# A change to a kernel

A Trainium2 kernel in Tile. Each change is traced through the code before it is run; then its result is given, and at the end why.

## The inputs

From the reference program:

~~~python
D_MODEL = 1024
BATCH = 1
SEQ = 1024
DEPTH = 1
N_MIXERS = 4
GROUP_WIDTH = D_MODEL // N_MIXERS
HEAD_DIM = 64
BLOCK = 128
N_META = 16
SWA_HEADS = GROUP_WIDTH // HEAD_DIM
SWA_KV_HEADS = SWA_HEADS // 2
SWA_GROUP = SWA_HEADS // SWA_KV_HEADS
SWA_WINDOW = 128
DIFF_HEADS = GROUP_WIDTH // HEAD_DIM
DIFF_V_DIM = HEAD_DIM
DIFF_QK_DIM = HEAD_DIM // 2
RWKV_HEADS = GROUP_WIDTH // HEAD_DIM
RWKV_HEAD_SIZE = HEAD_DIM
DECAY_LORA = 64
AAA_LORA = 64
GATE_LORA = 128
CONV_CH = GROUP_WIDTH
CONV_WIDTH = 31
CONV_NORM_GROUPS = 4
REL_BUCKETS = 32
REL_MAX_DIST = 128
N_EXPERTS = 16
N_EXPERT_GROUPS = 4
EXPERTS_PER_GROUP = N_EXPERTS // N_EXPERT_GROUPS
TOP_K = 2
EXPERT_FF = 512
ALPHA = (2 * DEPTH) ** 0.25
BETA = (8 * DEPTH) ** -0.25
SWA_IN = (SWA_HEADS + 2 * SWA_KV_HEADS) * HEAD_DIM
DIFF_IN = 2 * DIFF_HEADS * 2 * DIFF_QK_DIM + DIFF_HEADS * DIFF_V_DIM
RWKV_IN = 3 * GROUP_WIDTH + DECAY_LORA + AAA_LORA + GATE_LORA
CONV_IN = 2 * CONV_CH
NEG = -1e30
~~~

The reference program's inputs, by name, type and shape:

~~~text
x: float32 [1, 1024, 1024]
meta: float32 [16, 1024]
ln0_g: float32 [1024]
ln0_b: float32 [1024]
w_in: float32 [1, 1024, 2816]
swa_sinks: float32 [1, 4]
rel_bias: float32 [32, 8]
diff_lq1: float32 [1, 32]
diff_lk1: float32 [1, 32]
diff_lq2: float32 [1, 32]
diff_lk2: float32 [1, 32]
diff_subln_g: float32 [1, 64]
rwkv_mu: float32 [1, 1024]
rwkv_w0: float32 [1, 256]
rwkv_w2: float32 [1, 64, 256]
rwkv_a0: float32 [1, 256]
rwkv_a2: float32 [1, 64, 256]
rwkv_g2: float32 [1, 128, 256]
rwkv_kk: float32 [1, 256]
rwkv_ka: float32 [1, 256]
rwkv_rk: float32 [1, 4, 64]
rwkv_lnx_g: float32 [1, 256]
rwkv_lnx_b: float32 [1, 256]
conv_w: float32 [1, 31, 256]
conv_b: float32 [1, 256]
conv_gn_g: float32 [1, 256]
conv_gn_b: float32 [1, 256]
w_out: float32 [1, 1024, 1024]
ln1_g: float32 [1, 1024]
ln1_b: float32 [1, 1024]
router_w: float32 [1024, 16]
router_b: float32 [16]
exp_w1: float32 [1, 16, 1024, 512]
exp_w3: float32 [1, 16, 1024, 512]
exp_w2: float32 [1, 16, 512, 1024]
ln2_g: float32 [1, 1024]
ln2_b: float32 [1, 1024]
~~~

## The kernel

This version passes the check below. Parts that the changes do not touch are left out, as marked.

~~~python
import math
from contextlib import ExitStack
import numpy as np
import concourse.bass as bass
import concourse.tile as tile
from concourse import mybir
from concourse.bass import ds
F32 = mybir.dt.float32
F32R = mybir.dt.float32r
BF16 = mybir.dt.bfloat16
I32 = mybir.dt.int32
AF = mybir.ActivationFunctionType
# ... lines 13 to 16 left out
P = 128
D = 1024
KT = D // P
S = 1024
NB = S // P
M = 16
NT = S + M
C = 64
NCH = 17
PADF = NCH * C - NT
NTP = NCH * C
NE = 16
EO = [4 * g + e for e in range(4) for g in range(4)]
FF = 512
CAP = 1024
ALPHA = 2.0 ** 0.25
NEG = -1e30
LAM0 = 0.8 - 0.6 * math.exp(-0.3 * 0)
DEC = math.exp(-0.5)
CW = 31
NC_ = 12
RAWS = 8
START = 14
EARLY = 4
NQ = 2
FIRST = slice(0, 4 * NQ - 3, 4)
LATE = 1
NEW = 3
HEARLY = 3
PREL = ("DVE", "Pool") * 4
PRE = len(PREL)
BO = (4, 5, 6, 7, 0, 1, 2, 3)
LATER = 1.5
GROUPS = ((4, 5), (6, 7), (0, 1), (2, 3))
SPREAD = 56.0
RPOST = (9.6, 57)
# ... lines 53 to 61 stand in the diff
IXAT = 10
LATN = 0.2
TPA = 4
PRA = dict(p6=10, p0=11, p2=12, p4=13, e0=14, p1=15, p3=16, p5=17, e1=18, c0=19, c1=21, p7=23)
D1 = .25
D2 = .35
DEARLY = 4
POOLC = ()
CH3 = [(0, 400), (400, 384), (784, 256)]
ENGINES = [mybir.EngineType.PE, mybir.EngineType.DVE, mybir.EngineType.Activation, mybir.EngineType.Pool, mybir.EngineType.SP]
def _const_arrays():
    p = np.arange(P)
    ident = np.eye(P)
    bd = (p[:, None] // 64 == p[None, :] // 64).astype(float)
    tri = (p[:, None] < p[None, :]).astype(float)
    s, t = p[:, None] % 64, p[None, :] % 64
    gmask = np.where(p[None, :] < 64, s < t, s <= t).astype(float)
    tt, ss = p[:, None] % 64, np.arange(64)[None, :]
    lev = [((tt // b) % 2 == 1) & (ss // b == tt // b - 1) for b in (2, 4, 8, 16, 32)]
    lev0 = (tt % 2 == 0) & (ss == tt + 1)
    id64 = (tt == ss)
    key = np.broadcast_to(16.0 - np.arange(16), (P, 16))
    cols = [ident, key, bd, tri, gmask, lev0] + lev + [id64]
    c1 = np.concatenate([np.asarray(c, np.float32) for c in cols], axis=1)
    e = np.arange(384)
    dist = 255 - e
    n = np.maximum(dist, 0)
    lr = np.log(np.maximum(n, 1).astype(np.float32) / np.float32(16)) / np.float32(math.log(8.0))
    large = np.minimum(16 + (lr * 16).astype(np.int32), 31)
    bk = np.where(n < 16, n, large)
    oh = np.zeros((2, 33, 384), np.float32)
# ... lines 93 to 98 left out
class Slot:
    def __init__(self, ring):
        self.ring, self.users = ring, []
class Step:
    pass
class O:
    pass
class Steps:
    LAT = LATN
    def __init__(self, rings):
        self.bufs, self.taken, self.todo = rings, {r: [] for r in rings}, []
    def add(self, eng, cost, fn, deps=(), prio=0.0, take=(), use=()):
        s = Step()
        s.eng, s.cost, s.fn, s.prio, s.end = eng, cost, fn, prio, None
        s.deps = [d for d in deps if d is not None]
        s.take, s.n = list(take), len(self.todo)
        for r in list(take) + list(use):
            r.users.append(s)
        self.todo.append(s)
        return s
# ... lines 119 to 159 left out
        assert all(s.end is not None for s in self.todo)
# ... lines 161 to 163 left out
def build(tc, A, out, dbg=None, upto=99):
# ... lines 165 to 167 left out
    V, G, ACT, T, SY = nc.vector, nc.gpsimd, nc.scalar, nc.tensor, nc.sync
# ... lines 169 to 177 left out
    def bank(tag, bufs, name=None):
        return ps.tile([P, 512], F32, name=name or tag, tag=tag, bufs=bufs)
    c0_ = cp.tile([P, 144], F32, name="c0_")
    SY.dma_start(c0_, A["c_one"][:, 0:144])
    ident, key16 = c0_[:, 0:128], c0_[:, 128:144]
# ... lines 183 to 185 left out
    cq = su.enter_context(tc.tile_pool(name="consts2", bufs=1))
# ... lines 187 to 198 left out
    MXT = lambda k: MX[:, k] if k < 6 else CY[:, k - 6]
# ... lines 200 to 209 left out
    xp = st0.enter_context(tc.tile_pool(name="x", bufs=5))
# ... lines 211 to 215 left out
    sA = Steps(dict(tp=TPA, acc=8 - TPA, full=3, raw=2, wsp=2, uraw=2, ud=1, ab=1, st=5, **{f"sp{i}": 1 for i in range(6)}, **{f"u{i}": 1 for i in range(8)}))
    add = sA.add
    dve = lambda n: .06 + n / 960
    act = lambda n: .05 + n / 1200
    pol = lambda n: .05 + n * 2.25 / 1000
    apool = O()
# ... lines 222 to 273 left out
    def load_unit(cols, pr):
        w, sr, ss = O(), Slot("raw"), Slot("wsp")
# ... lines 276 to 281 left out
        def hi():
            w.h = wp.tile([P, KT, P], F32R, name="wh128", tag="wh128")
            w.l = wp.tile([P, KT, P], F32R, name="wl128", tag="wl128")
            ACT.activation(w.h, w.raw, AF.Copy)
        def lo():
            V.tensor_tensor(w.l, w.raw, w.h.bitcast(F32), op=ALU.subtract)
# ... lines 288 to 292 left out
    def block_x(j):
        n = M if j == 0 else P
        w, ss = O(), Slot("st")
# ... lines 296 to 298 left out
        def s1():
            w.st = xp.tile([P, 2, 6], F32, name="st")
            w.mv = xp.tile([P, 2], F32, name="mv")
            for q in range(2):
                V.bn_stats(w.st[:n, q], w.t[:n, q * 512:(q + 1) * 512])
            V.bn_aggr(w.mv[:n], w.st[:n])
        def s2():
            ACT.activation(stat[:n, j, 0:1], w.mv[:n, 1:2], AF.Sqrt, bias=eps5[:n])
        def s3():
            V.reciprocal(stat[:n, j, 0:1], stat[:n, j, 0:1])
            V.scalar_tensor_tensor(stat[:n, j, 1:2], w.mv[:n, 0:1], -1.0, stat[:n, j, 0:1], op0=ALU.mult, op1=ALU.mult)
        def s4():
            ACT.activation(w.t[:n], w.t[:n], AF.Identity, scale=stat[:n, j, 0:1], bias=stat[:n, j, 1:2])
# ... lines 312 to 314 left out
        a = add("ACT", .2, s2, [a], p, use=[ss])
        a = add("DVE", .25, s3, [a], p, use=[ss])
        w.done = add("ACT", act(1024), s4, [a], p)
# ... lines 318 to 328 left out
    for gi, js in enumerate((range(0, 4), range(4, 7), range(7, 9))):
        c0, wid = CH3[gi]
        for k in range(KT):
            def one(k=k, gi=gi, js=js, c0=c0, wid=wid):
                w, sl, sf = O(), Slot("tp"), Slot("full")
                def tr():
                    w.tp = bank("tp", TPA)
                    o = 0
                    for j in js:
                        t, m = x_ready[j].t, x_ready[j].n
                        T.transpose(w.tp[:, o:o + m], t[:m, k * P:(k + 1) * P], ident[:m, :m])
# ... lines 340 to 343 left out
                def h():
                    ACT.activation(hh[:, k, c0:c0 + wid], w.tp[:, :wid], AF.Identity, scale=g0[:, k:k + 1], bias=b0[:, k:k + 1])
                def l():
                    G.tensor_tensor(hl[:, k, c0:c0 + wid], w.full[:, :wid], hh[:, k, c0:c0 + wid].bitcast(F32), op=ALU.subtract)
# ... lines 348 to 352 left out
                ld_[gi, k] = add("Pool", pol(wid), l, [f, hd[gi, k]], p, use=[sf])
            one()
    xdone += ld_.values()
    SPARE = dict(u6=0, hc0=1, hc1=2, u7=3, w=1, a=2, wi=3, pc=4)
    CYF = CY.rearrange("p a b -> p (a b)")
    UNITS = dict(u0=0, u2=1, u4=2, kk=3, k2=3, nr=4, bon=4, pi=5, u1=6, u3=7, u5=1)
    def U(name):
        v = O()
# ... lines 361 to 368 left out
    def proj(w, pr, evac, late=False):
        out_ = []
        for ci, (c0, wid) in enumerate(CH3):
            v, sl, last = O(), Slot("acc"), None
# ... lines 373 to 376 left out
            for z in range(0, len(ks), step):
                def mm(v=v, z=z, c0=c0, wid=wid):
                    if z == 0:
                        v.acc = bank("acc", 8 - TPA)
                    for y, (k, kind) in enumerate(ks[z:z + step]):
                        for wt, x in (((w.h, hh), (w.l, hh)) if kind == 0 else ((w.h, hl),)):
                            T.matmul(v.acc[:, :wid], wt[:, k], x[:, k, c0:c0 + wid], start=(z + y == 0 and wt is w.h), stop=(z + y == len(ks) - 1))
                part = ks[z:z + step]
                n_ = sum(2 - kind for k, kind in part)
                last = add("PE", n_ * wid / 2400, mm, [(ld_ if kind else hd)[ci, k] for k, kind in part] + [w.hd, w.ld, last], pr + .01 * ci,
                           take=[sl] if z == 0 else [], use=[w.ss] + ([sl] if z else []))
            out_.append(evac(v, c0, wid, last, sl))
        return out_
    ut = {}
    def rwkv_proj(i, pr):
        w = units.pop(i) if i in units else load_unit([(R0 + i * P, P)], pr)
        r, e, u = O(), O(), U(f"u{i}")
        r.sl = Slot({TA[0]: "sp3", TA[1]: "sp4"}.get(i, "uraw"))
        sd = Slot("ud")
        def z0():
            r.t = spare[3 + TA.index(i)][:, :NT + 1] if i in TA[:2] else apool.up.tile([P, NT + 1], F32, name="uraw", bufs=2)
            G.memset(r.t[:, 0:1], 0.0)
        z_ = add("Pool", .05, z0, [] if i in TA[:2] else [apool.open], pr, take=[r.sl])
        def evac(v, c0, wid, last, sl):
            return add("ACT", act(wid), lambda: ACT.activation(r.t[:, 1 + c0:1 + c0 + wid], v.acc[:, :wid], AF.Copy), [last, z_], pr, use=[sl, r.sl])
        es = proj(w, pr, evac, i in TA[:2])
        def diff_():
            e.d = apool.up.tile([P, NT], F32, name="ud", bufs=1)
            G.tensor_tensor(e.d, r.t[:, 0:NT], r.t[:, 1:NT + 1], op=ALU.subtract)
            u.get()
            G.memset(u.t[:, :PADF], 0.0)
        def mix():
            V.scalar_tensor_tensor(u.t[:, PADF:], e.d, mu[:, i:i + 1], r.t[:, 1:NT + 1], op0=ALU.mult, op1=ALU.add)
        a = add("Pool", pol(NT), diff_, es + [apool.open], pr, take=[sd, u.sl], use=[r.sl])
        u.done = add("DVE", dve(NT), mix, [a, cb_], pr, use=[sd, u.sl, r.sl])
# ... lines 412 to 418 left out
    def rwkv_elem(ct, pr):
        wa, r, k, v = ut[6], ut[ct], ut[2 + ct], ut[4 + ct]
        w, a, wi, pc, pi, kk, nr, k2, bon = (U(n) for n in ("w", "a", "wi", "pc", "pi", "kk", "nr", "k2", "bon"))
        ab, sab = O(), Slot("ab")
# ... lines 423 to 425 left out
        E = el[ct] = O()
        def alloc(u, pad):
            def go():
                u.get()
                G.memset(u.t[:, :PADF], pad)
            return go
        w_ = add("Pool", .05, alloc(w, 1.0), after_("w"), pr, take=[w.sl])
        a_ = add("Pool", .05, alloc(a, 0.0), after_("a"), pr, take=[a.sl])
        wi_ = add("Pool", .05, alloc(wi, 1.0), after_("wi") + [units0], pr, take=[wi.sl])
        sg = {}
        for t, h0, b, z in ((w, 0, w0, w_), (a, 64, a0, a_)):
            sg[t] = []
            for c0, wid in CHN:
                sl, x = Slot("tp"), O()
                def mm(x=x, h0=h0, c0=c0, wid=wid):
                    x.acc = bank("tp", TPA)
                    T.matmul(x.acc[:, :wid], w2s[h0:h0 + 64, ct * P:(ct + 1) * P], wa.t[h0:h0 + 64, c0:c0 + wid], start=True, stop=True)
                def sig(x=x, t=t, b=b, c0=c0, wid=wid):
                    ACT.activation(t.t[:, c0:c0 + wid], x.acc[:, :wid], AF.Sigmoid, bias=b[:, ct:ct + 1])
                m_ = add("PE", wid * 4 / 2400, mm, [wa.ready, cb_, z], pr, take=[sl], use=used(wa))
                sg[t].append(add("ACT", act(wid), sig, [m_, z], pr, use=[sl] + used(t)))
        e1 = add("ACT", act(NT), lambda: ACT.activation(wi.t[:, PADF:], w.t[:, PADF:], AF.Exp, scale=DEC), sg[w] + sg[a] + [wi_], pr, use=used(w, wi))
        e2 = add("ACT", act(NT), lambda: ACT.activation(w.t[:, PADF:], w.t[:, PADF:], AF.Exp, scale=-DEC), [e1], pr, use=used(w))
# ... lines 449 to 459 left out
        s2 = add("DVE", dve(NTP) + .1, scan2, [e1] + d1last, pr, take=[pi.sl], use=used(wi))
        E.w = s1 = add("DVE", dve(NTP) + .2, scan1, [e2, s2, units0] + after_("pc"), pr, take=[pc.sl], use=used(w))
        def newton1():
            V.tensor_tensor(wi.t, pi.t, pc.t, op=ALU.mult)
        def newton2():
            V.scalar_tensor_tensor(pi.t, wi.t, 2.0, pi.t, op0=ALU.subtract, op1=ALU.mult)
        n1 = add("DVE", dve(NTP), newton1, [s1, s2], pr, use=used(pi, pc, wi))
        E.wi = n2 = add("DVE", dve(NTP), newton2, [n1], pr, use=used(pi, wi))
        def sq():
            kk.get()
            ACT.activation(kk.t, k.t, AF.Square, scale=kkv[:, ct:ct + 1])
        q_ = add("ACT", act(NTP), sq, [k.done, cb_] + after_("nk"), pr, take=[kk.sl], use=used(k))
        ns = []
        for z, (c0, wid) in enumerate(CHA):
            sl, x = Slot("tp"), O()
            def mm(x=x, c0=c0, wid=wid):
                x.acc = bank("tp", TPA)
                T.matmul(x.acc[:, :wid], bd, kk.t[:, c0:c0 + wid], start=True, stop=True)
            def mx_(x=x, c0=c0, wid=wid, z=z):
                if z == 0:
                    nr.get()
                V.tensor_scalar(nr.t[:, c0:c0 + wid], x.acc[:, :wid], 1e-24, None, op0=ALU.max)
            m_ = add("PE", wid * 4 / 2400, mm, [q_], pr, take=[sl], use=used(kk))
            ns.append(add("DVE", .15 + wid / 960, mx_, [m_] + ns[:1] + after_("bo"), pr, take=[nr.sl] if z == 0 else [], use=[sl] + (used(nr) if z else [])))
        l1 = add("ACT", act(NTP), lambda: ACT.activation(nr.t, nr.t, AF.Ln), ns, pr, use=used(nr))
        l2 = add("ACT", act(NTP), lambda: ACT.activation(nr.t, nr.t, AF.Exp, scale=-0.5), [l1], pr, use=used(nr))
# ... lines 486 to 494 left out
        def ar1():
            G.tensor_tensor(ab.t[:, :, 1, :], c3(r.t), c3(pc.t), op=ALU.mult)
        def ka_():
            G.tensor_tensor(k2.t, k2.t, a.t, op=ALU.mult)
# ... lines 499 to 502 left out
        def bk(h, own):
            q = slice(64 * h, 64 * h + 64)
# ... lines 505 to 507 left out
        E.pc = b1_ = add("Pool", pol(NTP), ar1, [b0_, r.done], pr, use=[sab] + used(r, pc))
        g1 = add("Pool", pol(NTP), ka_, [b0_] + sg[a], pr - .1, use=used(k2, a))
# ... lines 510 to 512 left out
        rk = add("Pool", pol(NTP), lambda: G.tensor_tensor(r.t, r.t, k.t, op=ALU.mult), [b1_, g3], pr, use=used(r, k))
        bo = []
        for q in range(2):
            sl, x = Slot("tp"), O()
            c0 = C + 512 * q
            def mm(x=x, c0=c0):
                x.acc = bank("tp", TPA)
                T.matmul(x.acc, bdr[:, ct], r.t[:, c0:c0 + 512], start=True, stop=True)
            def bm(x=x, c0=c0, q=q):
                if q == 0:
                    bon.get()
                V.tensor_tensor(bon.t[:, 512 * q:512 * q + 512], x.acc, v.t[:, c0:c0 + 512], op=ALU.mult)
            m_ = add("PE", .85, mm, [rk], pr, take=[sl], use=used(r))
# ... lines 526 to 531 left out
    def conv_proj(ct, pr):
        gs, hc = U("gs"), U(f"hc{ct}")
        prev = el[1]
        def ev1(v, c0, wid, last, sl):
            def go():
                if c0 == 0:
                    gs.get()
                ACT.activation(gs.t[:, c0:c0 + wid], v.acc[:, :wid], AF.Sigmoid)
            f = add("ACT", act(wid), go, [last] + gl[:1], pr, take=[gs.sl] if c0 == 0 else [], use=[sl] + ([gs.sl] if c0 else []))
# ... lines 541 to 546 left out
        def z0():
            hc.get()
            CV[ct] = hc.t
            G.memset(hc.t[:, :CW - 1], 0.0)
        z_ = add("Pool", .05, z0, [prev.w, prev.a, units0], pr, take=[hc.sl])
        def ev2(v, c0, wid, last, sl):
            return add("DVE", .15 + wid / 960, lambda: V.tensor_tensor(
                hc.t[:, CW - 1 + c0:CW - 1 + c0 + wid], v.acc[:, :wid], gs.t[:, c0:c0 + wid], op=ALU.mult), [last, z_] + es, pr + .5, use=[sl, gs.sl, hc.sl])
# ... lines 555 to 561 left out
    ls = cq.tile([P, 2], F32, name="ls")
    nlam = cq.tile([P, 1], F32, name="nlam")
    subg = cq.tile([P, 1], F32, name="subg")
    cnt = rp0.tile([P, NE], F32, name="cnt")
    table = dp.tile([NE * CAP, 2], I32, name="table")
# ... lines 567 to 585 left out
    def tb_neg():
# ... lines 587 to 590 left out
        V.tensor_reduce(ls, lp_, axis=AX.X, op=ALU.add)
        V.tensor_scalar(subg, subg, 1.0 - LAM0, None, op0=ALU.mult)
    def tb_lam():
        V.tensor_tensor(nlam, ls[:, 1:2], ls[:, 0:1], op=ALU.subtract)
        V.tensor_scalar(nlam, nlam, LAM0, None, op0=ALU.subtract)
    a = add("DVE", .7, tb_neg, [tl_], TB)
    lse = add("ACT", .2, lambda: ACT.activation(ls, ls, AF.Exp), [a], TB)
    add("DVE", .3, tb_lam, [lse], TB)
    tdone = []
    for w, (h0, h1) in enumerate(((0, 8), (8, 12))):
        def one(w=w, h0=h0, h1=h1):
            x, sl, sg = O(), Slot("tp"), Slot(f"sp{1 + w}")
            gb = spare[1 + w][:h1 - h0, :384]
            def mm():
                x.g = bank("tp", TPA)
                T.matmul(x.g[:h1 - h0, :384], relx[:, h0:h1], oh[:, w], start=True, stop=True)
            a = add("PE", .4, mm, [tl_], TB, take=[sl, sg], use=[scy])
            a = add("DVE", .5, lambda: V.tensor_scalar(gb, x.g[:h1 - h0, :384], -1.0, None, op0=ALU.mult), [a], TB, use=[sg, sl])
            tdone.append(add("SY", 4, lambda: SY.dma_start(skew[h0:h1], gb.unsqueeze(1).to_broadcast([h1 - h0, P, 384])), [a], TB, use=[sg]))
        one()
    def empty():
        G.memset(zt, 0)
        G.iota(zt[:, :, 0], pattern=[[1, P]], base=S, channel_multiplier=0)
# ... lines 614 to 662 left out
    bpl = st2.enter_context(tc.tile_pool(name="bias", bufs=1))
# ... lines 664 to 671 left out
    RINGS = dict(abv=3, gs=2, bz=2, X=3, Tt=2, um=2, lv=2, r=2, sp0=2, s1=3, pu=1, ca=1, cs=1, cp=1, cy=1,
# ... lines 673 to 675 left out
    st_ = Steps(RINGS)
# ... lines 677 to 693 left out
    pol = lambda n: .1 + n * 2.25 / 1000
    def project(cols, pr, evac):
        add = st_.add
# ... lines 697 to 713 left out
        for c0, wid in CH3:
            sa_ = Slot("acc")
            v = O()
            last = None
            for j in range(3):
# ... lines 719 to 724 left out
                last = add("PE", KT * wid / 2400, mm_, [h_, l_, last] if j == 2 else [h_, last], pr,
# ... lines 726 to 728 left out
    def qk_evac(i, scale):
        def go(v, sa_, last, c0, wid, pr):
            sh, sl = Slot("qhi"), Slot("qlo")
            def e1():
                v.hi = rt("qhi", [400], F32R)
                ACT.activation(v.hi[:, :wid], v.acc[:, :wid], AF.Copy, scale=scale)
            def e2():
                v.lo = rt("qlo", [400], F32R)
                V.scalar_tensor_tensor(v.lo[:, :wid], v.acc[:, :wid], scale, v.hi[:, :wid].bitcast(F32), op0=ALU.mult, op1=ALU.subtract)
            def e3():
                SY.dma_start(dqk[i, 0][:, c0:c0 + wid], v.hi[:, :wid].bitcast(F32))
                SY.dma_start(dqk[i, 1][:, c0:c0 + wid], v.lo[:, :wid].bitcast(F32))
            a = st_.add("ACT", act(wid), e1, [last], pr, take=[sh], use=[sa_])
            b = st_.add("DVE", dve(wid), e2, [a], pr, take=[sl], use=[sa_, sh])
            return [st_.add("SY", .2, e3, [b], pr, use=[sh, sl])]
        return go
    def v_evac(i):
        def go(v, sa_, last, c0, wid, pr):
            sh = Slot("qhi")
            def e1():
                v.hi = rt("qhi", [400], F32R).bitcast(F32)
                ACT.activation(v.hi[:, :wid], v.acc[:, :wid], AF.Copy)
            def e3():
                SY.dma_start(dvv[i][:, c0:c0 + wid], v.hi[:, :wid])
            a = st_.add("ACT", act(wid), e1, [last], pr, take=[sh], use=[sa_])
            return [st_.add("SY", .2, e3, [a], pr, use=[sh])]
        return go
    GR = [[0]] + [[c, c + 1] for c in range(1, NCH, 2)]
    def load_group(i, ring_dep=()):
# ... lines 758 to 760 left out
        o.slot = Slot("abv")
        def go():
            o.ab = rt("abv", [2, 2, 4, C])
            o.v = rp.tile([P, 2, 2, C], F32, name="vch", bufs=RINGS["abv"])
            for ct in range(2):
                SY.dma_start(o.ab[:, ct, :nc_], dab[ct][:, o.chunks[0]:o.chunks[0] + nc_])
                SY.dma_start(fl(o.v[:, ct, :nc_]), dv[ct][:, o.chunks[0] * C:(o.chunks[0] + nc_) * C])
        o.loaded = st_.add("SY", 3.5, go, after, prio=i, take=[o.slot])
        return o
    def prep(i):
# ... lines 771 to 776 left out
        add = st_.add
# ... lines 778 to 829 left out
        def mm(dst, lhs, rhs):
            for ct, ci, par in units:
                q, r, j = HALF[par], HALF[1 - par], idx(ct, ci)
                T.matmul(dst[q, j * C:(j + 1) * C], lhs(q, r, j, par), rhs(q, r, j, par), start=True, stop=True)
        sl_ = Slot("pu")
# ... lines 835 to 868 left out
    def chain(i):
        o = grp[i]
        add = st_.add
        p2 = lambda t: t.rearrange("p (a c) -> p a c", c=C)
        for ci, c in enumerate(o.chunks):
# ... lines 874 to 930 left out
            if c > 0:
                sy = Slot("cy")
# ... lines 933 to 941 left out
    class Norms:
        def __init__(self, eps, pr):
            self.eps, self.pr, self.logs, self.w = eps, pr, [], []
        def add(self, y, deps):
            add, pr = st_.add, self.pr
            w, s1_, s2_, w.s3 = O(), Slot("tp"), Slot("tp"), Slot("sq")
            w.y = y
            def a1():
                w.a = bank2("tp")
                T.matmul(w.a, bdm, y, start=True, stop=True)
            def a2():
                V.tensor_tensor(y, y, w.a, op=ALU.subtract)
            def a3():
                w.sq = rt("sq", [512])
                ACT.activation(w.sq, y, AF.Square)
            def a4():
                w.a = bank2("tp")
                T.matmul(w.a, bdm, w.sq, start=True, stop=True)
            def a5():
                ACT.activation(w.sq, w.a, AF.Ln, bias=self.eps)
            a = add("PE", .9, a1, deps, pr, take=[s1_])
            a = add("DVE", dve(512), a2, [a], pr, use=[s1_])
            a = add("ACT", act(512), a3, [a], pr, take=[w.s3])
            a = add("PE", .9, a4, [a], pr, take=[s2_], use=[w.s3])
            self.logs.append(add("ACT", act(512), a5, [a], pr, use=[s2_, w.s3]))
            self.w.append(w)
            return w
        def finish(self, extra=()):
            add, pr = st_.add, self.pr
            last = None
            for w in self.w:
# ... lines 973 to 976 left out
                last = add("ACT", act(512), a6, self.logs + list(extra) + [last], pr, use=[w.s3])
                w.out = add("DVE", dve(512), a7, [last], pr, use=[w.s3])
            return last
    def conv(ct, nm):
        hc, y = CV[ct], CY[:, ct]
        last = None
        for j in range(CW):
# ... lines 984 to 988 left out
            last = st_.add("DVE", 1.13, tap, [last], 50 + ct)
        return [nm.add(y[:, 512 * q:512 * q + 512], [last]) for q in range(2)]
    def conv_silu(ct, q, w, last):
        y, add = w.y, st_.add
# ... lines 993 to 1002 left out
        add = st_.add
# ... lines 1004 to 1049 left out
    def values(i, pr, deps):
# ... lines 1051 to 1056 left out
        for j0 in (0, 4, 8):
            j1 = min(j0 + 4, 9)
# ... lines 1059 to 1061 left out
            def t1(v=v, j0=j0, j1=j1):
# ... lines 1063 to 1075 left out
    def load_qk(s, deps):
# ... lines 1077 to 1080 left out
        def go():
            t = qkb[s] = [at_(f"qk{z}", [NT], F32R) for z in range(4)]
            if s < 2:
                r = 64 * s
                for w in range(2):
                    ld(t[w], 2, w, r, 64, [[0, 2]])
                    ld(t[2 + w], w, 0, r, 64, [[WS, 2]])
            else:
                hp_, hh_ = divmod(s - 2, 2)
                for c in range(2):
                    r = 64 * hh_ + 32 * c
                    for z in range(2):
                        ld(t[c][64 * z:64 * z + 64], 3 + hp_, 0, r, 32, [[WS, 2]])
                        ld(t[2 + c][64 * z:64 * z + 64], 5 + hp_, z, r, 32, [[0, 2]])
# ... lines 1095 to 1110 left out
    def swa(kv, i, pr, tabs, vals):
        w = O()
        add = st_.add
# ... lines 1114 to 1144 left out
        def t1():
# ... lines 1146 to 1183 left out
    def diff(h, i, pr, tabs, vals):
        w = O()
        add = st_.add
# ... lines 1187 to 1262 left out
        last = []
        for b0 in range(0, len(blocks), 4):
# ... lines 1265 to 1268 left out
            def t1(v=v, bl=bl, b0=b0):
# ... lines 1270 to 1302 left out
    def finish(k, qs, pr, nm=None):
        add = st_.add
# ... lines 1305 to 1324 left out
        for q in qs:
            sl, v = Slot("tp"), O()
            def b1(v=v, q=q):
                v.tb = bank2("tp")
                for j in range(4):
                    T.transpose(v.tb[:, j * P:(j + 1) * P], ob[k][:, 4 * q + j], ident)
            def b2(v=v, q=q):
                ACT.activation(MX[:, k, 512 * q:512 * q + 512], v.tb, AF.Copy, scale=1.0 if k < 2 else subg[:, 0:1])
            a = add("PE", .45, b1, deps, pr, take=[sl], use=[obs[k]])
            ready[k, q].append(add("ACT", act(512), b2, [a], pr, use=[sl]))
    after = [st_.add("W", START, lambda: None)]
# ... lines 1336 to 1343 left out
    for ct in range(2):
        nm = Norms(eps5, 6)
        cw_ = conv(ct, nm)
        last = nm.finish()
        for q, w in enumerate(cw_):
            conv_silu(ct, q, w, last)
    sw = [st_.add("SY", 0, switch, sp_, 0)]
    load_qk(0, sw)
    tabs = [st_.add("SY", 6, tables, after, 30)]
    tabs = [st_.add("DVE", 1.6, far_bias, tabs, 5)]
# ... lines 1354 to 1369 left out
    for q in range(2):
# ... lines 1371 to 1377 left out
        gx = O()
# ... lines 1379 to 1382 left out
    slot_r, slot_h, raw = [MXT(k) for k in range(RAWS)], [], {}
    free_r = list(slot_r)
    def load_raw(i):
        if i >= NE * NC_:
            return
        e, c = divmod(i, NC_)
# ... lines 1389 to 1396 left out
    def high(i):
        ACT.activation(slot_h[i % HLS][0], raw[i], AF.Copy)
    def low(i, eng):
        h, l = slot_h[i % HLS]
        eng.tensor_tensor(l, raw[i], h.bitcast(F32), op=ALU.subtract)
        free_r.append(raw.pop(i))
    so = ExitStack()
    T3 = O()
    KO = (0, 1, 6, 7, 2, 4, 5, 3)
    EARLYW = 3
    rb, ebase = [rp0.tile([P, NE], F32, name=n) for n in ("rb", "ebase")]
    slots = rp0.tile([P, NB, 2], I32, name="slots")
# ... lines 1409 to 1412 left out
    def free_rwkv():
        srw.close()
        T3.a = so.enter_context(tc.tile_pool(name="wouta", bufs=1, reuse_waits="tile"))
# ... lines 1416 to 1424 left out
        T3.rw = T3.a.tile([P, KT, NE], F32, name="rw")
# ... lines 1426 to 1429 left out
    def free_scores():
        spy.close()
        T3.ps = spy.enter_context(tc.tile_pool(name="psz", bufs=1, space=PSUM))
    def free_att():
        st3.close()
        mw = ctx.enter_context(tc.tile_pool(name="moew", bufs=1, side="right"))
        T3.b = so.enter_context(tc.tile_pool(name="woutb", bufs=2))
        weights(mw, KO[EARLYW:])
        slot_h.extend([mw.tile([P, D], F32R, name=f"wf{n}{i}") for n in "hl"] for i in range(NEW))
        slot_h.extend((T3.wh[k], T3.wl[k]) for k in KO[EARLYW:])
# ... lines 1440 to 1449 left out
    add = st_.add
# ... lines 1451 to 1453 left out
    def consts3():
# ... lines 1455 to 1460 left out
        G.iota(T3.iota, pattern=[[1, P]], base=0, channel_multiplier=0, allow_small_or_imprecise_dtypes=True)
        G.iota(tok2[:, :, 0], pattern=[[0, NB]], base=0, channel_multiplier=1, allow_small_or_imprecise_dtypes=True)
        G.iota(tok2[:, :, 1], pattern=[[P, NB]], base=0, channel_multiplier=0, allow_small_or_imprecise_dtypes=True)
        G.iota(T3.tokid, pattern=[[P, NB]], base=0, channel_multiplier=1)
# ... lines 1465 to 1470 left out
    def wo_chunk(n, k):
        w, sl = O(), Slot("wor")
# ... lines 1473 to 1476 left out
        def h():
            ACT.activation(T3.wh[k], w.r, AF.Copy)
        def g():
            (V if n % 2 else G).tensor_tensor(T3.wl[k], w.r, T3.wh[k].bitcast(F32), op=ALU.subtract)
        a = arrive(add("SY", 1.5, l, [dep], pr, take=[sl]))
        a = add("ACT", act(D), h, [a], pr, use=[sl])
        b = add("DVE" if n % 2 else "Pool", dve(D) if n % 2 else pol(D), g, [a], pr, use=[sl])
        return a, b
    def out_block(n_, b):
        s = slice(P * b, P * b + P)
        w, sz, sm_ = O(), Slot("z"), Slot("m")
# ... lines 1488 to 1491 left out
        def xn():
            ACT.activation(w.z, w.z, AF.Identity, scale=stat[:, b + 1, 0:1], bias=stat[:, b + 1, 1:2])
        def mul(eng, t, op):
            def go():
                (V if eng == "DVE" else G).tensor_tensor(w.z, w.z, t(), op=op)
            return go
        a = add("SY", 1.5, l, [fr] if n_ < 2 else [fa] + [x[1] for x in wod.values()], pr - 1.5 + (0 if n_ < 2 else 1), take=[sz])
        inorder("zl", a)
        a = arrive(a)
        a = add("ACT", act(D), xn, [a], pr, use=[sz])
        for t, dep, op in ((lambda: T3.g0r, cd["g0r"], ALU.mult), (lambda: T3.b0r, cd["b0r"], ALU.add)):
            a = add("Pool", pol(D), mul("Pool", t, op), [a, dep], pr, use=[sz])
        h0 = a
        def mh():
            w.mh, w.ml = ring("m", T3.m)
            for k0, k1, src in ((0, 6, MX[:, :, s]), (6, 8, CY[:, :, s])):
                ACT.activation(w.mh[:, k0:k1], src, AF.Copy)
        def ml():
            for k0, k1, src in ((0, 6, MX[:, :, s]), (6, 8, CY[:, :, s])):
                V.tensor_tensor(w.ml[:, k0:k1], src, w.mh[:, k0:k1].bitcast(F32), op=ALU.subtract)
# ... lines 1512 to 1516 left out
        accs = [(O(), Slot("oacc")) for n in range(2)]
        last = [None, None]
        for i, k in enumerate(KO):
            for n in range(2):
# ... lines 1521 to 1527 left out
                last[n] = add("PE", .645, mm_, [hm, lm, wod[k][0], wod[k][1], last[n], fs], p_, take=[sl] if i == 0 else [],
                              use=[sm_] + ([sl] if i else []))
        wdone.extend(last)
        for n in range(2):
            v, sl = accs[n]
            def za(v=v, n=n):
                if n == 0:
                    w.st = T3.b.tile([P, 2, 6], F32, name="st", bufs=3)
                w_ = slice(512 * n, 512 * n + 512)
                V.scalar_tensor_tensor(w.z[:, w_], v.o, 1.0 / ALPHA, w.z[:, w_], op0=ALU.mult, op1=ALU.add)
                V.bn_stats(w.st[:, n], w.z[:, w_])
            zd.append(add("DVE", 2 * dve(512), za, [last[n], h0] + zd, pr, use=[sl, sz]))
        def s1():
            w.mv, w.rs = o2("mv", 2), o2("rs", 1)
            V.bn_aggr(w.mv, w.st)
        def s2():
            ACT.activation(w.rs, w.mv[:, 1:2], AF.Sqrt, bias=T3.epsa)
        def s3():
            V.scalar_tensor_tensor(w.z, w.z, w.mv[:, 0:1], T3.g1r, op0=ALU.subtract, op1=ALU.mult)
        def s4(q):
            if q == 0:
                V.reciprocal(w.rs, w.rs)
            w_ = slice(512 * q, 512 * q + 512)
            V.scalar_tensor_tensor(w.z[:, w_], w.z[:, w_], w.rs[:, 0:1], T3.b1r[:, w_], op0=ALU.mult, op1=ALU.add)
        a = add("DVE", .2, s1, zd, pr)
        c = add("ACT", 1.6, s2, [a], pr)
        a = add("DVE", dve(D), s3, [a, cd["g1r"]], pr, use=[sz])
        a = hz = add("DVE", dve(512) + .2, lambda: s4(0), [a, c, cd["b1r"]], pr, use=[sz])
        a = add("DVE", dve(512), lambda: s4(1), [a], pr, use=[sz])
# ... lines 1557 to 1562 left out
        add("SY", 2.5, sp_, [a], pr, use=[sz])
        sh = Slot("hT")
        ev = []
        for q in range(2):
            sl, v = Slot("tp"), O()
            def t1(v=v, q=q):
# ... lines 1569 to 1571 left out
                for k in range(4):
                    T.transpose(v.tb[:, k * P:(k + 1) * P], w.z[:, (4 * q + k) * P:(4 * q + k + 1) * P], ident)
            def t2(v=v, q=q):
                ACT.activation(w.hT[:, 4 * q:4 * q + 4].rearrange("p a b -> p (a b)"), v.tb, AF.Copy)
            t_ = add("PE", .43, t1, [(hz, a)[q]], pr, take=[sl] + ([sh] if q == 0 else []), use=[sz] + ([sh] if q else []))
# ... lines 1577 to 1580 left out
        def r1(q):
            if r == q == 0:
                g.rl = ring("rw", rwb)
            for k in range(4 * q, 4 * q + 4):
                T.matmul(g.rl[:, NE * r:NE * r + NE], w.hT[:, k], T3.rw[:, k], start=(k == 0), stop=(k == KT - 1))
# ... lines 1586 to 1590 left out
    def route(g, pr):
# ... lines 1592 to 1596 left out
        def r2():
            g.sc = t("sc", [2, NE])[:, :n]
            ACT.activation(g.sc.rearrange("p a b -> p (a b)"), g.rl[:, :n * NE], AF.Sigmoid)
# ... lines 1600 to 1606 left out
        def r3():
            bi = g.bi = t("bi", [2, NE])[:, :n]
            V.tensor_tensor(bi, g.sc, all_(rb, NE), op=ALU.add)
# ... lines 1610 to 1618 left out
            V.tensor_scalar(flat, flat, 1.0, 1e30, op0=ALU.subtract, op1=ALU.mult)
            V.tensor_tensor(b4, b4, flat.unsqueeze(2).to_broadcast([P, 4 * n, 4]), op=ALU.add)
        def r3b():
            g.ohs = [t(f"ohs{j}", [2, NE])[:, :n] for j in range(2)]
            best(g.bi, g.ohs[0])
            V.scalar_tensor_tensor(g.bi, g.ohs[0], -3e30, g.bi, op0=ALU.mult, op1=ALU.add)
        def r3c():
            best(g.bi, g.ohs[1])
            g.selb = t("selb", [2, NE], BF16)[:, :n]
            V.tensor_tensor(g.selb, g.ohs[0], g.ohs[1], op=ALU.add)
        def r4():
            g.pp = ring("rw", rwb)
            for c in range(n + 1):
                for q in range(min(c + 1, n)):
                    T.matmul(g.pp[:, c * NE:c * NE + NE], T3.trib if q == c else T3.oneb, g.selb[:, q], start=(q == 0), stop=(q == min(c, n - 1)))
        def r5():
            g.tw = t("tw", [2, NE])[:, :n]
# ... lines 1636 to 1642 left out
            V.reciprocal(gm, gm)
# ... lines 1644 to 1647 left out
        def r5c():
            g.base = T3.b.tile([P, NQ], F32, name="base", bufs=2)
            V.tensor_tensor(g.base, cnt[:, FIRST], ebase[:, FIRST], op=ALU.subtract)
        def r6():
            V.tensor_tensor(g.rel, g.pp[:, 0:n * NE].rearrange("p (a b) -> p a b", b=NE)[:, :, FIRST], all_(g.base, NQ), op=ALU.add)
# ... lines 1653 to 1656 left out
        def r6b():
            pos, sf = t("pos", [2, NE])[:, :n], t("sf", [2, 2])[:, :n]
            V.tensor_tensor(pos, g.pp[:, 0:n * NE].rearrange("p (a b) -> p a b", b=NE), all_(cnt, NE), op=ALU.add)
            V.tensor_tensor(cnt, cnt, g.pp[:, n * NE:n * NE + NE], op=ALU.add)
# ... lines 1661 to 1664 left out
        def r7(q, j):
            G.indirect_dma_start(out=table, out_offset=bass.IndirectOffsetOnAxis(ap=slots[:, b0 + q, j:j + 1], axis=0),
# ... lines 1667 to 1690 left out
        for q in range(n):
            for j in range(2):
                if g.late:
                    late.append((r7, q, j))
                else:
                    add("Pool", 2.7, lambda q=q, j=j: r7(q, j), [c, cntd[-1]], pr)
    grp_of = {}
    for bs in GROUPS:
        g_ = O()
# ... lines 1700 to 1703 left out
    cd = dict(g0r=ld(lambda: T3.g0r, bcast(A["ln0_g"]), -.8, fr), b0r=ld(lambda: T3.b0r, bcast(A["ln0_b"]), -.75, fr),
# ... lines 1705 to 1712 left out
    for i, eng in enumerate(PREL):
        a = add("ACT", act(D), lambda i=i: high(i), (wdone if i >= NEW else []) + [raws[i]] + (sgd[-1:] if i >= HEARLY else []), SB + 20 + i)
        a = add(eng, dve(D) if eng == "DVE" else pol(D), lambda i=i, eng=eng: low(i, V if eng == "DVE" else G), [a] + ((ixd if i >= DEARLY else lnd)[-1:] if eng == "DVE" else []), SB + 20 + i)
        add("SY", 1.5, lambda i=i: load_raw(i + RAWS), [a], SB + 20 + i)
    est_ = st_.run()
# ... lines 1718 to 1728 left out
    cnti = rp0.tile([1, NE], I32, name="cnti")
    V.tensor_tensor(cnti, cnt[0:1], ebase[0:1], op=ALU.subtract)
    sm = ExitStack()
    mp = sm.enter_context(tc.tile_pool(name="moe", bufs=1, reuse_waits="tile"))
    slot_h += [[mp.tile([P, D], F32R, name=f"w{n}{i}") for n in "hl"] for i in range(len(slot_h), HLS)]
    ahead = PRE
    def split_to(i):
        nonlocal ahead
        while ahead < min(i, NE * NC_):
            high(ahead)
            low(ahead, G if ahead % NC_ in POOLC and ahead >= NC_ else V)
            load_raw(ahead + RAWS)
            ahead += 1
    def piece(i):
        return slot_h[i % HLS]
    xge = mp.tile([P, D], F32, name="xge")
    ixe = mp.tile([P, S // P, 2], I32, name="ixe")
    def gather(ix, xg=None):
        if xg is None:
            xg = mp.tile([P, D], F32, name="xg", bufs=2)
        G.indirect_dma_start(out=xg, out_offset=None, in_=dh1, in_offset=bass.IndirectOffsetOnAxis(ap=ix[:, 0:1], axis=0))
        return xg
    def transposed(src, n, dst, tag="tp", bufs=2):
        for q in range(0, n, 4):
            m = min(4, n - q)
            tb = bank(tag, bufs)
            for k in range(m):
                T.transpose(tb[:, k * P:(k + 1) * P], src[:, (q + k) * P:(q + k + 1) * P], ident)
            s = slice(q * P, (q + m) * P)
            ACT.activation(dst[:, 0, s], tb[:, :m * P], AF.Copy)
            V.tensor_tensor(dst[:, 1, s], tb[:, :m * P], dst[:, 0, s].bitcast(F32), op=ALU.subtract)
    def prep(xg, xt=None):
        if xt is None:
            xt = mp.tile([P, 2, D], F32R, name="xt", bufs=2)
        transposed(xg, KT, xt, "acc", 3)
        return xt
    def first(e, xt, half, a, cs):
        w = [piece(e * NC_ + 4 * half + c) for c in range(4)]
# ... lines 1767 to 1775 left out
    def second(e, at, o, ks, ns):
        w = {k: piece(e * NC_ + 8 + k) for k in ks}
# ... lines 1778 to 1780 left out
    def scatter(ix, y):
        G.indirect_dma_start(out=acc_, out_offset=bass.IndirectOffsetOnAxis(ap=ix[:, 0:1], axis=0), in_=y, in_offset=None,
                             compute_op=ALU.add)
    def block(e, xt, ix, upto_, hook, hook2, tag=""):
        act = mp.tile([P, FF], F32, name="act", tag="act")
        at = mp.tile([P, 2, FF], F32R, name="at", tag="at")
        y = mp.tile([P, D], F32, name="y", tag="y" + tag)
        upto_(9)
        a0, a1 = bank("acc", 3) if tag else bank("m0", 1), bank("acc", 3)
# ... lines 1790 to 1798 left out
        o = [bank("rw", 2) for _ in range(2)]
# ... lines 1800 to 1804 left out
        upto_(HLS)
        gate = ix.bitcast(F32)[:, 1:2]
        for n in range(2):
# ... lines 1808 to 1810 left out
            if n == 0:
                ACT.activation(y[:, 0:512], o[0], AF.Copy, scale=gate)
# ... lines 1813 to 1820 left out
    def extra(e, j, ix):
        if j >= S // P:
            return
        with tc.If(counts[EO[e]] > j * P, label=f"more{e}_{j}"):
            if e in (0, NE - 1) and j == 1:
                nxt()
            ix1 = ixe[:, j]
            if j + 1 < S // P:
                G.dma_start(ix1, table[EO[e] * CAP + (j + 1) * P:EO[e] * CAP + (j + 2) * P])
                gather(ix1, xge)
            y = block(e, xte, ix, lambda n: None, lambda: foretell(e, j + 1), nxt, "e")
            if e < NE - 1:
# ... lines 1833 to 1840 left out
    ixs = mp.tile([P, 2, NE, 2], I32, name="ixs")
    def load_ixs():
        for j in range(2):
            SY.dma_start(ixs[:, j], table.rearrange("(e q p) o -> q p e o", e=NE, p=P)[j], allow_slow_non_contiguous=True)
    counts = [nc.values_load(cnti[0:1, e:e + 1], min_val=0, max_val=S) for e in range(NE)]
    G.memset(xge, 0.0)
    xte = mp.tile([P, 2, D], F32R, name="xte")
    xts = {0: prep(xgs[0])}
    def more(e):
        if e == 0:
            load_ixs()
        with tc.If(counts[EO[e]] > P):
            gather(ixs[:, 1, EO[e]], xge)
        if e + 2 < NE:
            xgs.append(gather(ixs[:, 0, EO[e + 2]]))
    for e in range(NE - 1):
        def hook():
            xts[e + 1] = prep(xgs[e + 1])
            foretell(e, 1)
        def upto_(n):
            split_to(e * NC_ + n)
            if e == 0 and n == IXAT:
                more(e)
        if e:
            more(e)
        if e == NE // 2:
            g2r = mp.tile([P, D], F32, name="g2r")
            SY.dma_start(g2r, bcast(A["ln2_g"][0]))
        if e == NE - 2:
            b2r = mp.tile([P, D], F32, name="xg", bufs=2)
            SY.dma_start(b2r, bcast(A["ln2_b"][0]))
        ix = ixs[:, 0, EO[e]]
        y = block(e, xts[e], ix, upto_, hook, nxt if e else lambda: None)
        scatter(ix, y)
        extra(e, 1, ixs[:, 1, EO[e]])
    more(NE - 1)
    foretell(NE - 1, 1)
    V.memset(eps5, 1e-5 / ALPHA ** 2)
    e, ix = NE - 1, ixs[:, 0, EO[NE - 1]]
    gate = ix.bitcast(F32)[:, 1:2]
# ... lines 1881 to 1887 stand in the diff
    pol = lambda n: .1 + n * 2.25 / 1000
    def put_rows(ix, y):
        G.indirect_dma_start(out=out, out_offset=bass.IndirectOffsetOnAxis(ap=ix[:, 0:1], axis=0), in_=y, in_offset=None)
    def root(j0, j1):
        ACT.activation(rs[:, j0:j1], mv[:, j0:j1, 1], AF.Sqrt, bias=eps5)
    def late(ix, y):
        st = mp.tile([P, 2, 6], F32, name="st2", bufs=2)
        gather_rows(ix, xge)
        V.tensor_tensor(y, y, xge, op=ALU.add)
        for q in range(2):
            V.bn_stats(st[:, q], y[:, q * 512:(q + 1) * 512])
        V.bn_aggr(mv[:, NB], st)
        root(NB, NB + 1)
        V.reciprocal(rs[:, NB:], rs[:, NB:])
        V.scalar_tensor_tensor(y, y, mv[:, NB, 0:1], g2r, op0=ALU.subtract, op1=ALU.mult)
        V.scalar_tensor_tensor(y, y, rs[:, NB:], b2r, op0=ALU.mult, op1=ALU.add)
        put_rows(ix, y)
    def gather_rows(ix, x):
        G.indirect_dma_start(out=x, out_offset=None, in_=acc_, in_offset=bass.IndirectOffsetOnAxis(ap=ix[:, 0:1], axis=0))
    gr = add("Pool", 1.1, lambda: gather_rows(ix, xa), [add("W1", 3, lambda: None)])
    hs, ls = {}, {}
    for i in range(ahead, NE * NC_):
        eng = "Pool" if i % NC_ in LATEP else "DVE"
        hs[i] = add("ACT", act_(D), lambda i=i: high(i), (), -30 + .01 * i)
        ls[i] = add(eng, dve(D) if eng == "DVE" else pol(D), lambda i=i, eng=eng: low(i, V if eng == "DVE" else G), [hs[i]], -30 + .01 * i)
        if i + RAWS < NE * NC_:
            add("SY", 1.5, lambda i=i: load_raw(i + RAWS), [ls[i]], 0)
    hl_ = lambda *c: [x for k in c for x in (hs.get(e * NC_ + k), ls.get(e * NC_ + k))]
    B = O()
    B.act = mp.tile([P, FF], F32, name="act", tag="act")
    B.at = mp.tile([P, 2, FF], F32R, name="at", tag="at")
    B.y = mp.tile([P, D], F32, name="y", tag="y")
    xt = xts[e]
    B.a = [bank("m0", 1), bank("acc", 3)]
    B.o = [bank("rw", 2), bank("rw", 2)]
    last = None
    sl_ = []
    for half in range(2):
        for cs in ((0, 1), (2, 3)):
            last = add("PE", 2.6, lambda half=half, cs=cs: first(e, xt, half, B.a[half], cs), hl_(*[4 * half + c for c in cs]) + [last], -20)
        h = slice(256 * half, 256 * half + 256)
        a = add("ACT", .35, lambda h=h, half=half: ACT.activation(B.act[:, h], B.a[half][:, 0:256], AF.Silu), [last], -20)
        sl_.append(a)
        a = add("DVE", .35, lambda h=h, half=half: V.tensor_tensor(B.act[:, h], B.act[:, h], B.a[half][:, 256:512], op=ALU.mult), [a], -20)
        v = O()
        def t1(v=v, half=half):
            v.tb = bank("tp", 2)
            for k in range(2):
                T.transpose(v.tb[:, k * P:(k + 1) * P], B.act[:, 256 * half + k * P:256 * half + (k + 1) * P], ident)
        a = add("PE", .22, t1, [a], -20)
        a = add("ACT", .3, lambda v=v, h=h: ACT.activation(B.at[:, 0, h], v.tb[:, :256], AF.Copy), [a], -20)
        v.d = add("DVE", .35, lambda v=v, h=h: V.tensor_tensor(B.at[:, 1, h], v.tb[:, :256], B.at[:, 0, h].bitcast(F32), op=ALU.subtract), [a], -20)
        B.__dict__[f"t{half}"] = v.d
    sd = add("PE", 1.3, lambda: second(e, B.at, B.o, (0,), (0, 1)), [B.t0, last] + hl_(8))
    sd = add("PE", 1.3, lambda: second(e, B.at, B.o, (1,), (0, 1)), [B.t0, sd] + hl_(9))
    zs = []
    for n in range(2):
        sd = add("PE", 1.3, lambda n=n: second(e, B.at, B.o, (2, 3), (n,)), [B.t1, sd] + hl_(10, 11))
        def z_(n=n):
            if n == 0:
                B.st = mp.tile([P, 2, 6], F32, name="st2", bufs=2)
            w_ = slice(512 * n, 512 * n + 512)
            V.scalar_tensor_tensor(B.y[:, w_], B.o[n], gate, xa[:, w_], op0=ALU.mult, op1=ALU.add)
            V.bn_stats(B.st[:, n], B.y[:, w_])
        if n == 0:
            zst = Slot("st")
        zs.append(add("DVE", 1.25, z_, [sd, gr] + zs, -5, take=[zst] if n == 0 else [], use=[zst] if n else []))
    a = add("DVE", .2, lambda: V.bn_aggr(mv[:, NB], B.st), [zs[-1]], -5, use=[zst])
    c = add("ACT", .3, lambda: root(NB, NB + 1), [a] + sl_, -5)
    a = add("DVE", dve(D), lambda: V.scalar_tensor_tensor(B.y, B.y, mv[:, NB, 0:1], g2r, op0=ALU.subtract, op1=ALU.mult), [a], -5)
    c = add("DVE", .15, lambda: V.reciprocal(rs[:, NB:], rs[:, NB:]), [c], -5)
    yd_ = add("DVE", dve(D), lambda: V.scalar_tensor_tensor(B.y, B.y, rs[:, NB:], b2r, op0=ALU.mult, op1=ALU.add), [a, c], -5)
    stored, sq_, w2 = [], {}, {}
    def ln2(b, dep):
        w, ss = O(), Slot("st")
        s = slice(P * b, P * b + P)
        w2[b] = w
        def l():
            w.h = free_r.pop(0)
            SY.dma_start(w.h, acc_[s])
        def s1():
            st = mp.tile([P, 2, 6], F32, name="st2", bufs=2)
            for q in range(2):
                V.bn_stats(st[:, q], w.h[:, q * 512:(q + 1) * 512])
            V.bn_aggr(mv[:, b], st)
        a = add("SY", 1.46, l, [dep, w0], b)
        a = add(f"W{b + 2}", 2, lambda: None, [a])
        if b not in ACTST:
            w.s = add("DVE", 1.5, s1, [a], b, take=[ss])
            return
        def s2():
            w.t = mp.tile([P, D], F32, name="y", tag="ye")
            ACT.activation(w.t, w.h, AF.Identity, accum_out=mv[:, b, 0:1])
        def s3():
            V.tensor_scalar(mv[:, b, 0:1], mv[:, b, 0:1], -1.0 / D, None, op0=ALU.mult)
        def s4():
            ACT.activation(w.t, w.h, AF.Square, bias=mv[:, b, 0:1], accum_out=mv[:, b, 1:2])
# ... lines 1985 to 2008 stand in the diff
        ln2(b, ls[NE * NC_ - RAWS + b])
    for bs in LNG:
        fin(bs)
    add("Pool", 1.1, lambda: put_rows(ix, B.y), [yd_] + stored, 50)
    st_.run()
    extra(e, 1, ixs[:, 1, EO[e]])
    sm.close()
    pctx.close()
    ctx.close()
_INS = ['x', 'meta', 'ln0_g', 'ln0_b', 'w_in', 'swa_sinks', 'rel_bias', 'diff_lq1', 'diff_lk1', 'diff_lq2', 'diff_lk2',
        'diff_subln_g', 'rwkv_mu', 'rwkv_w0', 'rwkv_w2', 'rwkv_a0', 'rwkv_a2', 'rwkv_g2', 'rwkv_kk', 'rwkv_ka', 'rwkv_rk',
        'rwkv_lnx_g', 'rwkv_lnx_b', 'conv_w', 'conv_b', 'conv_gn_g', 'conv_gn_b', 'w_out', 'ln1_g', 'ln1_b',
        'router_w', 'router_b', 'exp_w1', 'exp_w3', 'exp_w2', 'ln2_g', 'ln2_b']
def kernel(**inputs):
    import concourse.bacc as bacc
    from concourse.bass_utils import run_bass_kernel_spmd
    nc = bacc.Bacc("TRN2", target_bir_lowering=False, num_devices=1)
    arrays, args = {}, {}
    feed = [(n, np.ascontiguousarray(inputs[n])) for n in _INS] + [("c_one", C1), ("c_oh", OH)]
    for name, a in feed:
        arrays[f"in_{name}_dram"] = a
        args[name] = nc.dram_tensor(f"in_{name}_dram", a.shape, mybir.dt.from_np(a.dtype), kind="ExternalInput").ap()
    out = nc.dram_tensor("out_0_dram", (S + P, D), F32, kind="ExternalOutput").ap()
    with tile.TileContext(nc) as tc:
        build(tc, args, out)
    r = run_bass_kernel_spmd(nc, [arrays], core_ids=[0])
    return np.asarray(r.results[0]["out_0_dram"])[:S].reshape(1, S, D)
~~~

## The check

Each version is built for the chip and then run in the instruction-level simulator with its race detector on. The run must end, and the outputs must be finite and agree with the reference within bounds. A version can fail by a data race, a semaphore race, a deadlock, NaN or inf, wrong values, a read of memory that it has not written, or a refusal by the build. The simulator fills memory that was never written with NaN and refuses most reads of bytes that still belong to an earlier tile. Tile gives a tile its slot at its first write; tiles of one tag take their slots in the order in which the code first writes them, while other ready work may be reordered; a deadlock over slots is found when the kernel is built.

## Change 1, to the kernel above

~~~diff
--- before.py
+++ after.py
@@ -53,9 +53,8 @@
 UP, DOWN = range(NB), range(NB - 1, -1, -1)
 ORDER = ([x for i in UP for x in ((0, 0, i), (1, 0, i))], [x for i in UP for x in ((0, 1, i), (1, 1, i))],
          [x for i in DOWN for x in ((1, 2, i), (1, 3, i))])
-LN2 = ("PP", "PD", "DD", "PD", "PD", "DD", "PD", "DD")
 LATEP = ()
-ACTST = (2, 4)
+ACTST = (2, 4, 6)
 LNW = 8
 LNG = ((0, 1), (2, 3, 4), (5, 6, 7))
 HLS = 15
@@ -1881,7 +1880,7 @@
     xa = mp.tile([P, D], F32, name="xg", bufs=2)
     mv = mp.tile([P, NB + 1, 2], F32, name="mv2")
     rs = mp.tile([P, NB + 1], F32, name="rs2")
-    st_ = Steps(dict(st=2))
+    st_ = Steps(dict(st=2, dg=4, pz=2, ye=1))
     add = st_.add
     dve = lambda n: .08 + n / 960
     act_ = lambda n: .2 + n / 1250
@@ -1985,24 +1984,39 @@
         def s5():
             V.tensor_scalar(mv[:, b, 0:1], mv[:, b, 0:1], -1.0, None, op0=ALU.mult)
             V.tensor_scalar(mv[:, b, 1:2], mv[:, b, 1:2], 1.0 / D, None, op0=ALU.mult)
-        a = add("ACT", 1.2, s2, [a] + sl_, b)
+        sy = Slot("ye")
+        a = add("ACT", 1.2, s2, [a] + sl_, b, take=[sy])
         a = add("DVE", .1, s3, [a], b - 3)
-        a = add("ACT", 1.2, s4, [a], b)
+        a = add("ACT", 1.2, s4, [a], b, use=[sy])
         w.s = add("DVE", .2, s5, [a], b - 3)
+    b2x, sel = slot_h[HLS - 1]
+    def rows2():
+        ACT.activation(b2x[0:33], b2r[0:33], AF.Copy)
+        V.tensor_tensor(b2x[32:33], b2r[32:33], b2x[32:33].bitcast(F32), op=ALU.subtract)
+        V.memset(sel[0:33, 0:P].bitcast(F32), 0.0)
+        V.memset(sel[0:1, 0:P].bitcast(F32), 1.0)
+        V.memset(sel[32:33, 0:P].bitcast(F32), 1.0)
+    rw2 = add("DVE", 3.0, rows2, [ls[NE * NC_ - 1]], -4)
     def fin(bs):
         j0, j1 = bs[0], bs[-1] + 1
         a = add("ACT", .3, lambda: root(j0, j1), [w2[b].s for b in bs] + sl_, j0)
-        def rc():
-            V.reciprocal(rs[:, j0:j1], rs[:, j0:j1])
-            V.scalar_tensor_tensor(mv[:, j0:j1, 1], mv[:, j0:j1, 0], -1.0, rs[:, j0:j1], op0=ALU.mult, op1=ALU.mult)
-        r = add("DVE", .4, rc, [a], j0 - 3)
+        r = add("DVE", .15, lambda: V.reciprocal(rs[:, j0:j1], rs[:, j0:j1]), [a], j0 - 3)
         for b in bs:
-            w = w2[b]
-            a = add("ACT", 1.13, lambda w=w, b=b: ACT.activation(w.h, w.h, AF.Identity, scale=rs[:, b:b + 1], bias=mv[:, b, 1:2]), [r], b)
-            for k, t, op in zip(LN2[b], (g2r, b2r), (ALU.mult, ALU.add)):
-                def go(k=k, t=t, op=op, w=w):
-                    (V if k == "D" else G).tensor_tensor(w.h, w.h, t, op=op)
-                a = add("DVE" if k == "D" else "Pool", dve(D) if k == "D" else pol(D), go, [a], b - 3)
+            w, dg, sd = w2[b], O(), Slot("dg")
+            c = add("DVE", dve(D), lambda w=w, b=b: V.scalar_tensor_tensor(w.h, w.h, mv[:, b, 0:1], g2r, op0=ALU.subtract, op1=ALU.mult), [w.s], b)
+            def diag(b=b, dg=dg):
+                dg.t = B.act[:, P * (b % 4):P * (b % 4) + P]
+                ACT.activation(dg.t, ident, AF.Copy, scale=rs[:, b:b + 1])
+            d = add("ACT", .3, diag, [r, B.t1], b, take=[sd])
+            for n in range(2):
+                v, sz = O(), Slot("pz")
+                h = slice(512 * n, 512 * n + 512)
+                def mm(w=w, v=v, dg=dg, h=h):
+                    v.o = bank("acc", 3)
+                    T.matmul(v.o, dg.t, w.h[:, h], start=True, stop=False)
+                    T.matmul(v.o, sel[0:33, 0:P], b2x[0:33, h], start=False, stop=True)
+                a = add("PE", 1.2, mm, [c, d, rw2, B.t1], b, take=[sz], use=[sd])
+                a = add("ACT", act_(512), lambda w=w, v=v, h=h: ACT.activation(w.h[:, h], v.o, AF.Copy), [a], b, use=[sz])
             stored.append(add("SY", 1.46, lambda b=b, w=w: SY.dma_start(out[P * b:P * b + P], w.h), [a], b))
     w0 = add("W0", LNW, lambda: None)
     for b in range(NB):
~~~

### Trace

1. Hunks in order.
 - Constants: `LN2` goes; `ACTST` gains block 6.
 - `Steps(dict(st=2, dg=4, pz=2, ye=1))`: three new bookkeeping rings.
 - `ln2`: `Slot("ye")` is taken by `s2` and used by `s4`.
 - `rows2`: writes `b2x, sel = slot_h[HLS - 1]` (slot 14), rows 0 to 32.
 - New are `c` (DVE, in place on `w.h`), `diag` (ACT into a 128-column slice of `B.act`), two matmuls per half row into `bank("acc", 3)`, and an ACT copy back to `w.h`.

2. Algebra. `c` gives (h − mean)·g2. `dg.t` is ident scaled per partition by `rs[:, b]`, a diagonal, so `dg.t.T @ w.h` multiplies row p by rs[p]. The second matmul adds `sel.T @ b2x`. Is `mv[:, b, 0]` the plain mean for each kind of block? For bn blocks `bn_aggr` gives it. For 2, 4, 6, `s2` leaves the sum, `s3` makes −mean, `s4` uses it as bias, and `s5` multiplies by −1.0, giving +mean, and scales the square sum by 1/D. `c` waits for `w.s`, which is `s5`, so the sign is right. `root` reads only index 1, and nothing overwrites it now that `rc` is gone.

3. The b2 rows. `ACT.activation(b2x[0:33], b2r[0:33], AF.Copy)` writes all 33 rows rounded. The DVE then replaces row 32 by b2 minus its rounded value. `b2r` is a broadcast load, so rows 0 and 32 hold the same vector. `sel` is zeroed over rows 0 to 32 and columns 0 to 127, then rows 0 and 32 become 1.0. The contraction gives hi + lo; rows 1 to 31 contribute finite × 0. Every byte that `sel[0:33, 0:P]` and `b2x[0:33, h]` read is written first. Both SBUF inputs of the subtract start at partition 32, one quadrant, so the Trainium skill's VectorE rule on two inputs starting in different quadrants is met.

4. Is slot 14 still holding a live weight piece? `slot_h` has 3 + 5 entries and grows to 15, so index 14 exists as two F32R [P, 1024] tiles of `mp`. Pieces with i % 15 = 14 end at 179 (11·15 + 14); 194 exceeds 191. Piece 179 is expert 14, c = 11, read by its `second` and by `extra(14, …)`, both written before the tail. Expert 15 uses 180..191, which are slots 0..11. After `st_.run()`, `extra(15, …)` also needs only slots 0..11. `rows2` additionally waits on `ls[191]`. Slot 14 is free.

5. `b2r` lifetime: it is a tile of tag `xg`, bufs 2. The last writes in order are xg14, xg15, `b2r`, `xa`. `xa` takes xg15's slot, already consumed by `prep(xgs[15])`. `b2r` itself is not altered, so `late` can still read it.

6. Is `sel` legal as an F32R operand when its bytes come from `memset(... .bitcast(F32))`? The values 0.0 and 1.0 need no rounding. Would a builder check demand an F32R producer? The Trainium skill states no such check. The body of `ld` is left out, so this is not proof. The doubt stays small and open.

7. Matmul shapes: `dg.t` [128,128] and `w.h` [128,512], both F32, into one 2 KiB bank with start=True; then K = 33, F32R, 128 × 512, start=False, stop=True. Same output columns and quadrants, so the second adds onto bits just set. Could the 33-row matmul race the 128-row one in the bank? Both occupy row groups from 0, so they are not disjoint row tiles; the Trainium skill says MATMULs start and complete in program order. K = 33 also appears to be used already in `relx`/`oh`, whose constant is (2, 33, 384).

8. PSUM tag `acc`, 3 buffers. Earlier holder: `B.a[1]`, first written by `first` for half 1 and last read by half 1's multiply. Every new matmul waits on `B.t1`, which follows that multiply, so `B.a[1]` is finished in emission before the first `v.o`. Ring `pz=2` permits two live `v.o`, under three buffers. A later `v.o` reuses a bank only after its copy, which Tile orders. No slot cycle.

9. `B.act` as diagonal store. Its readers are the two `t1` transposes. `diag` waits on `B.t1`, i.e. half 1's lo step. Is half 0's `t1` certainly emitted earlier? It carries the same priority −20, was added before half 1's `first` steps, and becomes ready about 1.3 µs after half 0's last `first`, while half 1 still needs two 2.6 µs steps. Half 1's own transposes come after those.

10. Slices: block b uses columns 128·(b % 4). Could `diag(4)` be emitted before `mm(0)` reads slice 0? `c(0)` has priority 0 and is ready right after stats 0; `d(0)` and `d(1)` share `r`, so `mm(0)` goes ahead of `mm(1)`. `d(4)` needs a free slot after 0, 1, 2, 3 and so finds 0 released. In the middle group, stats 2 pass through ACT, so `c(3)` may precede `c(2)`, and `mm(3)` could lead `mm(2)`. The danger would be `diag(6)` before `mm(2)`, yet `d(6)` needs stats 5, 6 and 7, later than `c(2)` at priority 2. Last trip: `diag(7)` on slice 3 waits for the same group while `mm(3)` is long emitted.

11. The store depends only on the n = 1 copy. Can n = 0's copy be emitted later? Both matmuls have equal deps and priority; n = 0 is added first, so its copy is ready 1.2 µs earlier on the same ACT list. The store then follows both, and Tile orders it against both writes of `w.h`. The n = 1 matmul reads columns 512..1023, untouched by n = 0's copy. The closing scatter `put_rows` still waits on `stored`.

12. `ye` ring: `w.t` has tag `ye` with one buffer. With three users, `s2(4)` before `s4(2)` would have both live in one buffer. The slot holds from `s2` to `s4`, so blocks 2, 4, 6 go one after another. `s3` has no slot need, so the holder always finishes. `extra(15)` uses tag `ye` after the run.

13. Engine legality: PSUM is read by ACT only; Pool loses its work and gains none. `AF.Copy` with a per-partition scale already appears with `subg` and `gate`. No tile is added, so space is unchanged. `LN2` has no other printed use.

14. Weighing. The riskiest new access is `diag` over `B.act`: `[r, B.t1]` closes it against the transposes, and `take=[sd]` with in-order priorities closes slice reuse. Remaining doubts are the unseen `Steps` tie rule and the bitcast memset feeding an F32R matmul. No printed line leads to a failure, so the forecast is a pass.

Verdict before the run: it passes the check (chance of passing: 83 in 100).

### Result

The version passed the check. It also gave the right result on a Trainium2 chip.

## Why change 1 passed

A near version deadlocked:

~~~text
DeadlockException: Deadlock detected!
Tile y_25109 (needed by I-25110, InstActivation from kernel.py::1979) is waiting for a slot of tag 'ye' of pool 'moe' (bufs=1); all of that tag's slots are held by y_25097.
If the tiles on a line above must be live at the same time, raise bufs= for their tag or give some of them another tag.
  line 2045, in kernel: with tile.TileContext(nc) as tc:
~~~

From that version to this one (the hunks that bear on the fault; 2 others are left out):

~~~diff
--- before.py
+++ after.py
@@ -1881,5 +1881,5 @@
     mv = mp.tile([P, NB + 1, 2], F32, name="mv2")
     rs = mp.tile([P, NB + 1], F32, name="rs2")
-    st_ = Steps(dict(st=2, dg=4, pz=2))
+    st_ = Steps(dict(st=2, dg=4, pz=2, ye=1))
     add = st_.add
     dve = lambda n: .08 + n / 960
@@ -1985,9 +1985,10 @@
             V.tensor_scalar(mv[:, b, 0:1], mv[:, b, 0:1], -1.0, None, op0=ALU.mult)
             V.tensor_scalar(mv[:, b, 1:2], mv[:, b, 1:2], 1.0 / D, None, op0=ALU.mult)
-        a = add("ACT", 1.2, s2, [a] + sl_, b)
+        sy = Slot("ye")
+        a = add("ACT", 1.2, s2, [a] + sl_, b, take=[sy])
         a = add("DVE", .1, s3, [a], b - 3)
-        a = add("ACT", 1.2, s4, [a], b)
+        a = add("ACT", 1.2, s4, [a], b, use=[sy])
         w.s = add("DVE", .2, s5, [a], b - 3)
-    (b2x, sel), dgs = slot_h[HLS - 3], [x for y in slot_h[HLS - 2:] for x in y]
+    b2x, sel = slot_h[HLS - 1]
     def rows2():
         ACT.activation(b2x[0:33], b2r[0:33], AF.Copy)
~~~

The place most likely to break was the single-buffer tag `ye`. `s2` writes a fresh tile there (`w.t = mp.tile([P, D], F32, name="y", tag="ye")`) and `s4` writes the same tile again. Blocks 2, 4 and 6 each do so. If the emitted order puts the next block's `s2` before the previous block's `s4`, the new tile's first write waits for a slot whose holder still has an access behind it on ACT.

The near version's message reports such a wait: `y_25109`, needed by an `InstActivation`, waits for tag `ye` (bufs=1), held by `y_25097`. Which blocks these are the message does not say; its line 1979, counted back from the hunk that begins at line 1985, is the activation of `s2`, which makes the `ye` tile in the tail. There the ACT adds for `s2` and `s4` carried no slot.

The passing version adds `ye=1` to the rings, `take=[sy]` on `s2` and `use=[sy]` on `s4`, so the list scheduler keeps one holder at a time. The deciding rule, one live tile per buffer of a tag, comes from the message.

The near version's diagonals lay in `slot_h[HLS - 2:]`; no run shows that placement at fault.

The trace in hindsight. Step 12 decided it: `ye` is held from `s2` to `s4`.

Step 4: "Expert 15 uses 180..191, which are slots 0..11" is right (180 = 12·15). Its "i % 15 = 14 end at 179" holds too.

Step 9 is false in "Its readers are the two `t1` transposes": the DVE multiply also reads `B.act`, but each half's transposes come after it, so the conclusion stands. Step 13 is loose in "No tile is added": each `v.o` is a new tile of tag `acc`, but no tag or buffer is added, so space is unchanged.

Steps 9, 10, 11 and 12 lean on the left-out body of `Steps.run`; step 10 closes slice reuse by priorities. The pass settles the bitcast memset doubt of step 6 for the build, and the chip run gave the right result.

To carry over. When a list-scheduled change adds another user of a tag with one buffer, check that a ring slot spans from the tile's first write to its last access, so that two tiles of the tag are never emitted interleaved.
